# AdaLN modulation columns summed by TensorE transposes and ScalarE accumulation, and gate rows spread by broadcast transposes

A Trainium2 kernel in raw Bass, reviewed for correctness before it was run.

## The reference

~~~python
import jax, jax.numpy as jnp
from jax import lax
import numpy as np
D_MODEL = 1024
BATCH = 1
SEQ = 1024
DEPTH = 1
D_MIX = D_MODEL
C_CONV = D_MIX // 2
V_HEAD = 64
N_HEADS = (D_MIX - C_CONV) // V_HEAD
QK_NOPE = 64
QK_ROPE = 32
QK_HEAD = QK_NOPE + QK_ROPE
Q_LORA = D_MODEL // 4
KV_LORA = D_MODEL // 8
CONV_K = 31
CONV_PAD = CONV_K // 2
D_FF = 256 * ((8 * D_MODEL // 3 + 255) // 256)
N_MOD = 9
W_IN_COLS = 2 * C_CONV + Q_LORA + KV_LORA + QK_ROPE
ROPE_THETA = 10000.0
Q_BLOCK = 128
EPS = 1e-6
kernel_name = "hybrid_conv_mla_macaron_adaln_encoder"
def _rms(x):
    xf = x.astype(jnp.float32)
    return (xf * lax.rsqrt(jnp.mean(xf * xf, axis=-1, keepdims=True) + EPS)).astype(x.dtype)
def _layernorm(x, g, b):
    xf = x.astype(jnp.float32)
    mu = jnp.mean(xf, axis=-1, keepdims=True)
    var = jnp.mean(jnp.square(xf - mu), axis=-1, keepdims=True)
    return ((xf - mu) * lax.rsqrt(var + 1e-5)).astype(x.dtype) * g + b
def _modulate(x, shift, scale):
    return _rms(x) * (1 + scale[:, None, :]) + shift[:, None, :]
def _swiglu(x, w_gate, w_up, w_down):
    return (jax.nn.silu(x @ w_gate) * (x @ w_up)) @ w_down
def _rope(x, cos, sin):
    half = x.shape[-1] // 2
    x1, x2 = x[..., :half], x[..., half:]
    return jnp.concatenate([x1 * cos - x2 * sin, x2 * cos + x1 * sin], axis=-1)
def _attention(q, k, v):
    B, S, H, Dq = q.shape
    nb = S // Q_BLOCK
    qb = q.reshape(B, nb, Q_BLOCK, H, Dq).transpose(1, 0, 2, 3, 4)
    scale = Dq ** -0.5
    def one_block(qblk):
        s = jnp.einsum('bqhd,bkhd->bhqk', qblk, k, preferred_element_type=jnp.float32) * scale
        p = jax.nn.softmax(s, axis=-1).astype(v.dtype)
        return jnp.einsum('bhqk,bkhd->bqhd', p, v)
    o = lax.map(one_block, qb)
    return o.transpose(1, 0, 2, 3, 4).reshape(B, S, H * v.shape[-1])
def setup_inputs(seed: int = 0) -> dict:
    key = jax.random.key(seed)
    ks = jax.random.split(key, 24)
    def w(k, shape, fan_in):
        return jax.random.normal(k, shape, jnp.float32) * (fan_in ** -0.5)
    def gain(k, shape):
        return 1.0 + 0.01 * jax.random.normal(k, shape, jnp.float32)
    def bias(k, shape):
        return 0.01 * jax.random.normal(k, shape, jnp.float32)
    L = DEPTH
    return {
        "x": jax.random.normal(ks[0], (BATCH, SEQ, D_MODEL), jnp.float32),
        "c": jax.random.normal(ks[1], (BATCH, D_MODEL), jnp.float32),
        "positions": jnp.broadcast_to(jnp.arange(SEQ, dtype=jnp.int32), (BATCH, SEQ)),
        "w_ada": w(ks[2], (L, D_MODEL, N_MOD * D_MODEL), D_MODEL),
        "b_ada": bias(ks[3], (L, N_MOD * D_MODEL)),
        "ffn1_wg": w(ks[4], (L, D_MODEL, D_FF), D_MODEL),
        "ffn1_wu": w(ks[5], (L, D_MODEL, D_FF), D_MODEL),
        "ffn1_wd": w(ks[6], (L, D_FF, D_MODEL), D_FF),
        "w_in": w(ks[7], (L, D_MODEL, W_IN_COLS), D_MODEL),
        "g_q_lat": gain(ks[8], (L, Q_LORA)),
        "g_kv_lat": gain(ks[9], (L, KV_LORA)),
        "w_q_up": w(ks[10], (L, Q_LORA, N_HEADS * QK_HEAD), Q_LORA),
        "w_kv_up": w(ks[11], (L, KV_LORA, N_HEADS * (QK_NOPE + V_HEAD)), KV_LORA),
        "g_q_head": gain(ks[12], (L, QK_HEAD)),
        "g_k_head": gain(ks[13], (L, QK_HEAD)),
        "conv_w": w(ks[14], (L, CONV_K, 1, C_CONV), CONV_K),
        "conv_b": bias(ks[15], (L, C_CONV)),
        "g_conv_ln": gain(ks[16], (L, C_CONV)),
        "b_conv_ln": bias(ks[17], (L, C_CONV)),
        "w_out": w(ks[18], (L, D_MIX, D_MODEL), D_MIX),
        "ffn2_wg": w(ks[19], (L, D_MODEL, D_FF), D_MODEL),
        "ffn2_wu": w(ks[20], (L, D_MODEL, D_FF), D_MODEL),
        "ffn2_wd": w(ks[21], (L, D_FF, D_MODEL), D_FF),
        "g_final": gain(ks[22], (L, D_MODEL)),
    }
def reference(x, c, positions, w_ada, b_ada, ffn1_wg, ffn1_wu, ffn1_wd, w_in,
              g_q_lat, g_kv_lat, w_q_up, w_kv_up, g_q_head, g_k_head,
              conv_w, conv_b, g_conv_ln, b_conv_ln, w_out,
              ffn2_wg, ffn2_wu, ffn2_wd, g_final):
    B, S, _ = x.shape
    inv_freq = 1.0 / (ROPE_THETA ** (jnp.arange(0, QK_ROPE, 2, dtype=jnp.float32) / QK_ROPE))
    ang = positions.astype(jnp.float32)[..., None] * inv_freq
    cos = jnp.cos(ang)[:, :, None, :].astype(x.dtype)
    sin = jnp.sin(ang)[:, :, None, :].astype(x.dtype)
    sc = jax.nn.silu(c)
    h = x
    for i in range(DEPTH):
        mod = sc @ w_ada[i] + b_ada[i]
        (sh1, s1, g1, shm, smx, gm, sh2, s2, g2) = jnp.split(mod, N_MOD, axis=-1)
        h = h + 0.5 * g1[:, None, :] * _swiglu(_modulate(h, sh1, s1), ffn1_wg[i], ffn1_wu[i], ffn1_wd[i])
        n = _modulate(h, shm, smx)
        z = n @ w_in[i]
        o1 = 2 * C_CONV
        o2 = o1 + Q_LORA
        o3 = o2 + KV_LORA
        u, cq, ckv, kr = z[..., :o1], z[..., o1:o2], z[..., o2:o3], z[..., o3:]
        a = u[..., :C_CONV] * jax.nn.sigmoid(u[..., C_CONV:])
        a = lax.conv_general_dilated(a, conv_w[i], window_strides=(1,),
                                     padding=[(CONV_PAD, CONV_PAD)],
                                     dimension_numbers=('NWC', 'WIO', 'NWC'),
                                     feature_group_count=C_CONV) + conv_b[i]
        a = jax.nn.silu(_layernorm(a, g_conv_ln[i], b_conv_ln[i]))
        q = ((_rms(cq) * g_q_lat[i]) @ w_q_up[i]).reshape(B, S, N_HEADS, QK_HEAD)
        kv = ((_rms(ckv) * g_kv_lat[i]) @ w_kv_up[i]).reshape(B, S, N_HEADS, QK_NOPE + V_HEAD)
        k_nope, v = kv[..., :QK_NOPE], kv[..., QK_NOPE:]
        k_rope = jnp.broadcast_to(kr[:, :, None, :], (B, S, N_HEADS, QK_ROPE))
        k = jnp.concatenate([k_nope, k_rope], axis=-1)
        q = _rms(q) * g_q_head[i]
        k = _rms(k) * g_k_head[i]
        q = jnp.concatenate([q[..., :QK_NOPE], _rope(q[..., QK_NOPE:], cos, sin)], axis=-1)
        k = jnp.concatenate([k[..., :QK_NOPE], _rope(k[..., QK_NOPE:], cos, sin)], axis=-1)
        att = _attention(q, k, v)
        mix = jnp.concatenate([a, att], axis=-1) @ w_out[i]
        h = h + gm[:, None, :] * mix
        h = h + 0.5 * g2[:, None, :] * _swiglu(_modulate(h, sh2, s2), ffn2_wg[i], ffn2_wu[i], ffn2_wd[i])
        h = _rms(h) * g_final[i]
    return h
_drawn_inputs = setup_inputs
def setup_inputs(seed=0):
    import zlib
    import numpy as np
    out = dict(_drawn_inputs(seed))
    spreads = {}
    factors = {'b_ada': 4.855,
     'g_q_lat': 8.0,
     'g_kv_lat': 8.0,
     'g_q_head': 8.0,
     'g_k_head': 8.0,
     'conv_b': 8.0,
     'g_conv_ln': 8.0,
     'b_conv_ln': 8.0,
     'g_final': 5.628}
    for name, (base, spread) in spreads.items():
        noise = np.random.default_rng([zlib.crc32(name.encode()), seed]).standard_normal(out[name].shape)
        drawn = base * np.exp(spread * noise) if base else spread * noise
        out[name] = __import__('jax').numpy.asarray(drawn.astype(out[name].dtype))
    for name, factor in factors.items():
        out[name] = (out[name] * factor).astype(out[name].dtype)
    return out
~~~

## The kernel before

This version passed the check below.

Parts that the change does not touch are left out, as marked.

~~~python
from contextlib import ExitStack
import numpy as np
import concourse.bass as bass
from concourse import mybir
from concourse.alu_op_type import AluOpType as ALU
ACT = mybir.ActivationFunctionType
AX_X = mybir.AxisListType.X
F32 = mybir.dt.float32
F32R = mybir.dt.float32r
I32 = mybir.dt.int32
P = 128
HALF = 512
EPS = 1e-6
HI, LO = 0, 1
PASSES = ((HI, HI), (HI, LO), (LO, HI))
def build(nc, A, out):
    D = A["x"].shape[2]
    S = A["x"].shape[1]
    FF = A["ffn1_wg"].shape[2]
    KC = D // P
    NT = S // P
    NH = S // HALF
    THALF = NT // NH
    CPG = 2
    GROUPS = FF // (CPG * P)
    GW = CPG * P
    CH = A["conv_b"].shape[1]
    CONV_K = A["conv_w"].shape[1]
    QL, KVL = A["g_q_lat"].shape[1], A["g_kv_lat"].shape[1]
    QK = A["g_q_head"].shape[1]
    NHD = A["w_q_up"].shape[2] // QK
    VH = (D - CH) // NHD
    NOPE = A["w_kv_up"].shape[2] // NHD - VH
    ROPE = QK - NOPE
    W_IN_L = QL + KVL + ROPE
    N_MOD = A["w_ada"].shape[2] // D
# ... lines 37 to 45 left out
    CONV_PAD = CONV_K // 2
    INV_FREQ = [float(np.float32(1) / np.float32(np.float32(10000.0) ** np.float32(j / ROPE))) for j in range(0, ROPE, 2)]
    ROUND = 12582912.0
    TWO_PI = (6.28125, 0.0019354820251464844, 2 * np.pi - 6.28125 - 0.0019354820251464844)
    PI_IN = 3.1415925
    with ExitStack() as ctx:
        def sem(name):
            return ctx.enter_context(nc.semaphore(name))
        def region(size, *variants):
            made = []
            for v in variants:
                with ExitStack() as inner:
                    used = 0
                    for name, shape, dt in v:
                        used += int(np.prod(shape[1:])) * 4
                        made.append(inner.enter_context(nc.sbuf_tensor(name, shape, dt)))
                    assert used <= size, (v, used, size)
            ctx.enter_context(nc.sbuf_tensor(f"region_{made[0].name}", [P, size // 4], F32))
            return made
        def sb(name, shape, dt=F32):
            return ctx.enter_context(nc.sbuf_tensor(name, shape, dt))
        KB = 1024
        ident = sb("ident", [P, P])
        ones = sb("ones", [P, P])
        CC = CH // P
        V_BADA, V_C = 0, N_MOD * KC
        V_CB = V_C + KC
        V_LG, V_LB = V_CB + CC, V_CB + 2 * CC
        V_GQ, V_GKV = V_CB + 3 * CC, V_CB + 3 * CC + QL // P
        NV = V_GKV + KVL // P
# ... lines 76 to 83 left out
        NZ = W_IN_L // 2
        ACW = S + CONV_K + 1
        HC = KC // 2
        FORM = [P, 2, HC, HALF]
# ... lines 88 to 104 left out
        X = (xh, xl)
# ... lines 106 to 112 left out
        EX = (E0, E1)
# ... lines 114 to 122 left out
        CZ = (czh, czl)
# ... lines 124 to 128 left out
        BLOCK_KC = ((0, 1), (2, 3, 4), (5, 6, 7))
# ... lines 130 to 151 left out
        ps = ctx.enter_context(nc.psum_tensor("ps", [P, 8, HALF], F32))
        MISC = 7
        vec_in = sem("vec_in")
        x_in = [sem(f"x_in{t}") for t in range(NT)]
        ada_in = [sem(f"ada_in{n}") for n in range(2)]
        consts = sem("consts")
        vec_tr = sem("vec_tr")
        vec_ok = sem("vec_ok")
        silu_ok = sem("silu_ok")
        ada01_in = [[sem(f"ada_block{st}_in{half}") for half in range(2)] for st in range(3)]
        first_step, first_sum, first_col = sem("first_step"), sem("first_sum"), sem("first_col")
        acc_used = sem("acc_used")
        col_half = sem("col_half")
        mod_ok = sem("mod_ok")
        ada_step = sem("ada_step")
        row_src = sem("row_src")
        row_mm = sem("row_mm")
        row_ok = sem("row_ok")
        final_out = sem("final_out")
        h_dram = nc.dram_tensor("h_saved_rows", (P, NT, D), F32).ap()
        class Sems:
            pass
        sumsq, mean_sq, rms_inv, scaled = sem("sumsq"), sem("mean_sq"), sem("rms_inv"), sem("scaled")
        turned, modulated, x_hi, x_lo = sem("turned"), sem("modulated"), sem("x_hi"), sem("x_lo")
        class Norm:
            def __init__(self, before, banks, forms):
                self.tiles, self.units = before * NT, before * NH * KC
                self.banks = banks
# ... lines 180 to 196 left out
        TAIL = 3
        P_OUTS = THALF * (2 + 1 + 2 + 2 + 3 + 2)
        FORMS_1, FIRST_1 = 14 * (GROUPS - 1), 2 * (GROUPS - 1)
        IN_GLU = {"g_in": 32, "u_in": 32, "gu_hi": 8, "gu_lo": 8, "gu_mm": 8, "silu": 8, "mul": 8}
        GATE_UP = ("g_in", "u_in", "gu_hi", "gu_lo", "gu_mm", "silu", "mul")
        IN_A_FFN = {"g_in": 16 * GROUPS, "u_in": 16 * GROUPS, "gu_hi": 4, "gu_lo": 4, "gu_mm": 4, "silu": 4, "mul": 4,
# ... lines 203 to 214 left out
        def ffn_sems(n):
# ... lines 216 to 228 left out
            g.hid = nc.dram_tensor(f"ffn{n}_hidden", (7, GROUPS, P, HALF), F32).ap()
# ... lines 230 to 236 left out
        FINAL = 3 * NT
        gfin = XS[:, THALF + 2]
        LAST_TILE = NT - 1
        TAIL_SUM, TAIL_MEAN = slice(3 * NT + 1, 3 * NT + 2), slice(3 * NT + 2, 3 * NT + 3)
# ... lines 241 to 244 left out
        U = counts(ffn_sem, IN_A_FFN)
# ... lines 246 to 267 left out
        TAIL_SQUARE, TAIL_HALF = 1, 2
        TAIL_MEAN_OK = 1
        TAIL_READY, TAIL_SCALED, TAIL_GAINED, TAIL_AHEAD, TAIL_LAST = 5, 6, 7, 8, 11
        ROW_OUT = {THALF: 9, THALF + 1: 10, THALF + 2: 12, THALF + 3: 13}
# ... lines 272 to 276 left out
        def act_hi_gu(e, f, g, c, gate_free, ms=(0, 1)):
            for m in ms:
                raw = (rawg, rawu)[m]
                e.wait_ge(*(f.g_in, f.u_in)[m](g * 16 + 16))
                if m == 0 and gate_free is not None:
                    e.wait_ge(*f.gu_mm(gate_free))
                e.activation(W1[:, c, m, HI], raw[:, :, c * P:(c + 1) * P], ACT.Copy).then_inc(f.gu_hi.sem, 1)
        def dve_lo_gu(e, f, g, c, m):
            raw = (rawg, rawu)[m]
# ... lines 286 to 289 left out
        STEPS = [(0, 0), (0, 1), (1, 0), (1, 1)]
        FIRST_STEPS = [(0, 0), (1, 0), (0, 1), (1, 1)]
# ... lines 292 to 331 left out
        PRODUCTS_OF = 7
        K_P1, K_P2, K_P3, K_P6, K_P7, K_P5, K_P4 = range(PRODUCTS_OF)
        RIGHT = (B11, B21, B22, T2, T3, T1, T4)
        Q11, Q12, Q21, Q22 = range(4)
        FIRST_M = 2
        LAST_M = 2 * GROUPS - 1
        ROW_M = FIRST_M + 7
        RING = 8
        OUTS = ("C11", "U2", "V", "C22", "W", "C12", "C21")
        QUARTERS = ("C11", "C22", "C12", "C21")
        STORED_FROM = {"C11": A11, "C12": S1_, "C21": A12, "C22": A22}
        QUARTER = {"C11": Q11, "C12": Q12, "C21": Q21, "C22": Q22}
# ... lines 344 to 347 left out
        def quadrant(M, c, j):
            return (rawg, rawu)[M % 2][:, j * HC:(j + 1) * HC, c * P:(c + 1) * P]
        def summed(n):
            return sums[:, n].rearrange("p (k j) -> p k j", j=P)
        def left_source(M, k):
# ... lines 353 to 356 left out
        def dve_first_sum(e, f, n, s):
# ... lines 358 to 363 left out
            if need:
                e.wait_ge(*f.w_sum(need))
            e.tensor_tensor(summed(s), a, b, op).then_inc(f.w_sum.sem, 1)
        def pool_sums(e, f, n, M):
            a11, a12, a21, a22 = (quadrant(M, c, j) for c in range(2) for j in range(2))
# ... lines 369 to 371 left out
            for s, (a, b, op, need, freed) in enumerate(((a21, a22, ALU.add, 0, K_P5), (summed(0), a11, ALU.subtract, 1, K_P6),
# ... lines 373 to 376 left out
                if need:
                    e.wait_ge(*f.w_sum(done + need))
                e.tensor_tensor(summed(s), a, b, op).then_inc(f.w_sum.sem, 1)
        def act_left_hi(e, f, M, k):
            src, need = left_source(M, k)
# ... lines 382 to 397 left out
        LAST_READ = {K_P2: "C11", K_P6: "U2", K_P7: "V", K_P5: "W", K_P4: "C21", K_P3: "C12"}
# ... lines 399 to 493 left out
        HIDDEN_AT = {A11: HID[:, Q11], A12: HID[:, Q21], S1_: HID[:, Q12], S2_: base[:, 6], S4_: base[:, 7], S3_: base[:, 5],
                     A22: HID[:, Q22]}
        MADE_BY_SUM = {S3_: 1, S1_: 2, S2_: 3, S4_: 4}
        GATED_AS = {A11: "C11", A12: "C21", A22: "C22"}
# ... lines 498 to 504 left out
        DOWN_STEPS = 7 * GROUPS
# ... lines 506 to 653 left out
        RESULTS_AT = {(J_P5, 3): (("C11", 0), ("C11", 1)), (J_P5, 4): (("C11", 2), ("C11", 3)), (J_P5, 5): (("C11*", 0), ("C11*", 1)),
# ... lines 655 to 665 left out
        P_ORDER = tuple(r for at_step in RESULTS_AT.values() for r in at_step if r[0][-1] != "+") + tuple(
            (w, t) for t in range(THALF) for w in ("C21", "C21*"))
        P_ORDER_OF = {r: n + 1 for n, r in enumerate(P_ORDER)}
# ... lines 669 to 694 left out
        def down_bank_free(e, f, j, t):
# ... lines 696 to 698 left out
            elif j == J_P2:
                if t == 0:
                    e.wait_ge(*f.w_out(out_made(LAST_M, "C21")))
                if t == 3:
                    e.wait_ge(mod_ok, N_MOD - 1)
            elif j == J_P5:
                e.wait_ge(*f.p_first(t + 1))
# ... lines 706 to 735 left out
        def act_scale_row(e, n, t):
            e.wait_ge(rms_inv, n.tiles + t + 1)
            e.activation(n.rows(t), H[:, t], ACT.Copy, scale=stat[:, 2 * NT + t:2 * NT + t + 1]).then_inc(scaled, 1)
        def act_norm(e, n, shift, scale, ready, before_unit, before_rows, before_second=None):
            for t in range(THALF):
# ... lines 741 to 758 left out
        T_ORDER = (T1, T3, T2, T4)
# ... lines 760 to 772 left out
        def act_hi_t(e, n, p):
            for i, (to, src) in enumerate(zip(T_ORDER, t_source(n, p))):
                e.wait_ge(t_add, n.t_forms + 4 * p + i + 1)
                e.activation(to[:, HI, p], src, ACT.Copy).then_inc(t_hi, 1)
        def dve_lo_t(e, n, p):
            for i, (to, src) in enumerate(zip(T_ORDER, t_source(n, p))):
                e.wait_ge(t_hi, n.t_forms + 4 * p + i + 1)
                e.tensor_tensor(to[:, LO, p], src, to[:, HI, p].bitcast(F32), ALU.subtract).then_inc(t_lo, 1)
        BY_FORM = (2, 1, 0, 3)
        def act_hi_late(e, n, i):
            for p in (2, 3):
                e.wait_ge(t_add, n.t_forms + 4 * p + i + 1)
                e.activation(T_ORDER[i][:, HI, p], t_source(n, p)[i], ACT.Copy).then_inc(t_hi, 1)
        def dve_lo_late(e, n, place):
            i = BY_FORM[place]
# ... lines 788 to 799 left out
        def pe_turn_unit(e, n, u):
# ... lines 801 to 806 left out
            for j in range(THALF):
                mm = e.transpose(ps[:, banks[i % len(banks)], j * P:(j + 1) * P],
                                 n.rows(h * THALF + j)[:, kc * P:(kc + 1) * P], ident[:])
            mm.then_inc(turned, 1)
        def modulated_at(n, u):
            h, i, kc = n.place(u)
# ... lines 813 to 815 left out
        def act_modulate(e, n, shift, scale, u):
            h, i, kc = n.place(u)
            e.wait_ge(turned, n.units + u + 1)
            if not n.forms and u >= 2:
                e.wait_ge(x_lo, n.units + u - 1)
            e.activation(modulated_at(n, u), ps[:, n.banks[h][i % len(n.banks[h])]], ACT.Identity,
                         bias=modc[:, shift * KC + kc:shift * KC + kc + 1],
                         scale=modc[:, scale * KC + kc:scale * KC + kc + 1]).then_inc(modulated, 1)
        def dve_cut_x(e, n, units):
            for u in units:
# ... lines 826 to 832 left out
        def sp_ada_piece(e, v, kc):
            if v == G1 and kc < 2:
                e.wait_ge(*fs[0].gu_mm(4))
            else:
                e.wait_ge(ada_step, v * KC + kc - 1)
            e.dma_start(ada_raw[:, kc % 2], ada_d[:, kc, v * D:(v + 1) * D]).then_inc(ada_in[kc % 2], 16)
        def dve_ada_piece(e, v, kc, src=None):
# ... lines 840 to 842 left out
            if kc == 0:
                if not isinstance(v, int) or v > SHM:
                    e.wait_ge(mod_ok, v - 1)
                elif v == SHM:
                    e.wait_ge(col_half, 2)
                elif v > 0:
                    e.wait_ge(acc_used, v)
                e.tensor_scalar(ada_acc[:], src, silu_c[:, kc:kc + 1], None, ALU.mult).then_inc(ada_step, 1)
            else:
                e.wait_ge(ada_step, v * KC + kc)
                e.scalar_tensor_tensor(out=ada_acc[:], in0=src, scalar=silu_c[:, kc:kc + 1], in1=ada_acc[:],
                                       op0=ALU.mult, op1=ALU.add).then_inc(ada_step, 1)
        BLOCKS = len(BLOCK_KC)
        FIRST_SMALL = 16 * 7
        REST_BANK = 3
        def acc_of(st):
            return ada_raw[:, st % 2, 0:2 * P * len(BLOCK_KC[st])]
        def dve_block_step(e, st, c):
# ... lines 861 to 872 left out
            if n == BLOCKS * KC - 1:
                ins.then_inc(ada_step, 2 * KC)
            else:
                ins.then_inc(first_step, 1)
        def pe_block_sum(e, st):
            if st < BLOCKS - 1:
                e.wait_ge(first_step, (st + 1) * KC)
            else:
                e.wait_ge(ada_step, 2 * KC)
            for v in range(2):
                for j, kc in enumerate(BLOCK_KC[st]):
# ... lines 884 to 888 left out
            else:
                mm.then_inc(acc_used, 2)
        def dve_block_column(e, st):
            if st < BLOCKS - 1:
                e.wait_ge(first_sum, st + 1)
            else:
                e.wait_ge(acc_used, 2)
            kcs = slice(BLOCK_KC[st][0], BLOCK_KC[st][-1] + 1)
            of_block = [x[:, 0:2 * KC].rearrange("p (v k) -> p v k", k=KC)[:, :, kcs] for x in (modc, ps[:, MISC], vect)]
            ins = e.tensor_tensor(*of_block, ALU.add)
            if st < BLOCKS - 1:
                ins.then_inc(first_col, 1)
            else:
                ins.then_inc(mod_ok, 2)
        def pe_gate1_half(e, h):
            if h == 0:
                e.wait_ge(ada_step, G1 * KC + KC)
                e.wait_ge(mod_ok, 2)
            else:
                e.wait_ge(col_half, h)
            e.matmul(ps[:, MISC], ones[:], ada_acc[:, h * HALF:(h + 1) * HALF], start=True, stop=True).then_inc(acc_used, 1)
        def pe_ada_sum(e, v):
            e.wait_ge(ada_step, v * KC + KC)
            if v == SHM:
                e.wait_ge(col_half, 2)
            else:
                e.wait_ge(mod_ok, v - 1)
            for j in range(KC):
                mm = e.matmul(ps[:, MISC, j:j + 1], ada_acc[:, j * P:(j + 1) * P], ones[:, 0:1], start=True, stop=True)
            mm.then_inc(acc_used, 2)
        def dve_ada_column(e, v):
            e.wait_ge(acc_used, 2 * v)
            cols = slice(v * KC, (v + 1) * KC)
            e.tensor_tensor(modc[:, cols], ps[:, MISC, 0:KC], vect[:, cols], ALU.add).then_inc(mod_ok, 1)
        def dve_gate1_row(e, h):
            e.wait_ge(acc_used, 2 * G1 + h - 1)
            half = grow[:, h * HALF:(h + 1) * HALF]
            e.tensor_tensor(half, ps[:, MISC], half, ALU.add).then_inc(col_half, 1)
        def dve_row_diag(e, v, row=grow):
            e.tensor_tensor(row[:].rearrange("p (k j) -> p k j", k=KC), ident[:].unsqueeze(1).broadcast_to([P, KC, P]),
                            modc[:, v * KC:(v + 1) * KC].unsqueeze(2).broadcast_to([P, KC, P]), ALU.mult).then_inc(row_src, 1)
        ROW_BANKS = (MISC, 4)
        def pe_row(e, r, row=grow):
            e.wait_ge(row_src, r + 1)
            for h in range(2):
                mm = e.matmul(ps[:, ROW_BANKS[h]], ones[:], row[:, h * HALF:(h + 1) * HALF], start=True, stop=True)
            mm.then_inc(row_mm, 1)
        def dve_row_copy(e, r, row=grow):
            e.wait_ge(row_mm, r + 1)
            for h in range(2):
                e.tensor_copy(row[:, h * HALF:(h + 1) * HALF], ps[:, ROW_BANKS[h]]).then_inc(row_ok, 1)
        def dve_half_row(e, f):
            e.tensor_scalar(grow[:], grow[:], 0.5, None, ALU.mult).then_inc(f.row_half.sem, 1)
        def ada_of(f, g):
            v = G1 + g - 2
            return v if f is fs[0] and 2 <= g and v < N_MOD else None
        def made_in(f, g):
            return ada_of(f, g - 1)
        def sp_load_rows(e, rows, tiles):
            for t in tiles:
                e.dma_start(H[:, t], rows[:, t]).then_inc(x_in[t], 16)
        def sp_ffn(e, f, w, rows):
# ... lines 951 to 962 left out
            if f is fs[0]:
                e.wait_ge(*f.gu_mm(4))
                e.dma_start(grow[:], A["b_ada"][:, G1 * D:(G1 + 1) * D].broadcast_to([P, D])).then_inc(g1_in, 16)
            else:
                e.wait_ge(t_lo, 8 * HC)
# ... lines 968 to 998 left out
        LAST_STORES = {4: (A22,), 6: (S3_, S1_), 7: (S2_, A12), 8: (S4_,)}
# ... lines 1000 to 1042 left out
        def act_hi_x(e, n, u):
            h, i, kc = n.place(u)
            e.wait_ge(modulated, n.units + u + 1)
            e.activation(x_form(h, kc, HI), modulated_at(n, u), ACT.Copy).then_inc(x_hi, 1)
        def dve_lo_x(e, n, u):
            h, i, kc = n.place(u)
            e.wait_ge(x_hi, n.units + u + 1)
            e.tensor_tensor(x_form(h, kc, LO), modulated_at(n, u), x_form(h, kc, HI).bitcast(F32), ALU.subtract).then_inc(x_lo, 1)
        def act_start(e, f, n):
# ... lines 1052 to 1054 left out
            def weights(c, m):
                e.wait_ge(*(f.g_in, f.u_in)[m](16))
                e.activation(W1[:, c, m, HI], (rawg, rawu)[m][:, :, c * P:(c + 1) * P], ACT.Copy).then_inc(f.gu_hi.sem, 1)
            def units(several):
                for u, after in zip(several, several[1:] + (None,)):
# ... lines 1060 to 1064 left out
            def block(st):
                if st < BLOCKS - 1:
                    e.wait_ge(first_col, st + 1)
                else:
                    e.wait_ge(mod_ok, 2)
                units(BLOCK_KC[st])
            square(0)
# ... lines 1072 to 1103 left out
        def dve_start(e, f, n):
# ... lines 1105 to 1117 left out
            e.wait_ge(vec_tr, 2)
            e.tensor_copy(vect[:, V_CB:NV], ps[:, REST_BANK, V_CB:NV]).then_inc(vec_ok, 1)
            e.wait_ge(small_in, FIRST_SMALL)
            e.tensor_scalar(gains[0:QK, 0:1], gains[0:QK, 0:1], float(QK) ** -0.5, None, ALU.mult).then_inc(vec_ok, 1)
# ... lines 1122 to 1169 left out
        def pe_start(e, f, n):
# ... lines 1171 to 1189 left out
            def turn_second(i):
                if i == HC - 1:
                    e.wait_ge(mod_ok, 2)
                elif i < HC:
                    e.wait_ge(modulated, n.units + KC - 2 + i)
# ... lines 1195 to 1221 left out
        def act_ffn(e, f, n):
            if f is fs[1]:
                act_first_group(e, f, n)
            for M in range(FIRST_M, LAST_M + 1):
                gate = M % 2 == 0
                for k in range(PRODUCTS_OF):
                    if k == 0 and not gate:
                        act_gate(e, f, M - 1, "C21")
                    if k == 1:
                        act_first(e, f, M)
                    if gate and k == 2:
                        act_gate(e, f, M, "C11")
                    if gate and k == 6:
                        act_gate(e, f, M, "C22")
                        act_gate(e, f, M, "C12")
                    if M < LAST_M:
                        act_left_hi(e, f, M + 1, k)
                    elif k == PRODUCTS_OF - 1:
                        for n in range(4):
                            act_cut(e, f, n)
        def dve_first_group(e, f, n):
            dve_hidden(e, f, 0)
            dve_cut_x(e, n, range(KC, 2 * KC))
            dve_hidden(e, f, 1)
            for p in (0, 1):
                dve_t(e, n, p)
            for p in (0, 1):
                dve_lo_t(e, n, p)
            dve_hidden(e, f, 2)
            dve_left_lo(e, f, FIRST_M, K_P1)
# ... lines 1252 to 1255 left out
            dve_hidden(e, f, 3)
            for p in (2, 3):
                dve_lo_t(e, n, p)
            for k in range(K_P6, PRODUCTS_OF):
                dve_left_lo(e, f, FIRST_M, k)
        def dve_ffn(e, f, n):
            (dve_start_group if f is fs[0] else dve_first_group)(e, f, n)
            for M in range(FIRST_M, LAST_M + 1):
                g, m = divmod(M, 2)
                pieces = {(0, 3): (0,), (0, 4): (1,), (0, 5): (2,), (0, 6): (3,), (1, 0): (4,), (1, 1): (5,), (1, 2): (6,),
                          (1, 3): (7,)} if ada_of(f, g) is not None else {}
                for k in range(PRODUCTS_OF):
                    made = made_in(f, g) if m == 0 and k in (1, 2, 3) else None
                    if made == G1 and k < 3:
                        if k == 1:
                            e.wait_ge(g1_in, 16)
                        dve_gate1_row(e, k - 1)
                        if k == 2:
                            e.wait_ge(col_half, 2)
                            dve_half_row(e, f)
                    elif made not in (None, G1) and k == 3:
                        dve_ada_column(e, made)
                    if f is fs[1] and M == ROW_M:
                        if k == 0:
                            dve_row_diag(e, G2)
                        elif k == 2:
                            dve_row_copy(e, 1)
                            e.wait_ge(row_ok, 4)
                            dve_half_row(e, f)
                    if k == 0 and M > FIRST_M:
                        dve_out(e, f, M - 1, "C21")
                    for what in ((), (), ("C11",), (), ("U2",), ("V",), ("C22", "W", "C12"))[k]:
                        dve_out(e, f, M, what)
                    if M < LAST_M:
                        dve_left_lo(e, f, M + 1, k)
                    elif k >= 4:
                        dve_cut(e, f, k - 4)
                    for kc in pieces.get((m, k), ()):
                        dve_ada_piece(e, ada_of(f, g), kc)
            dve_out(e, f, LAST_M, "C21")
            e.wait_ge(*f.row_half(1))
        def pool_ffn(e, f, n):
            if f is fs[1]:
                pool_sums(e, f, n, FIRST_M)
            for M in range(FIRST_M, LAST_M + 1):
                if M < LAST_M:
                    pool_sums(e, f, n, M + 1)
                if M == FIRST_M:
                    pool_hidden_sums(e, f, n, 0, (0, 1))
                elif M % 2 == 0:
# ... lines 1306 to 1312 left out
            pool_gated(e, f, LAST_M, "C21")
            pool_hidden_sums(e, f, n, GROUPS - 1, (1,))
        def pe_ffn(e, f, n):
            for M in range(FIRST_M, LAST_M + 1):
                g, m = divmod(M, 2)
                made = made_in(f, g)
                for k in range(PRODUCTS_OF):
                    if f is fs[1] and M == ROW_M and product_bank(M, k) == ROW_BANKS[1]:
                        e.wait_ge(row_ok, 4)
                    pe_product(e, f, n, M, k)
                    if m == 0 and k < 2 and made == G1:
                        pe_gate1_half(e, k)
                    elif (m, k) == (0, 1) and made is not None:
                        pe_ada_sum(e, made)
                    if f is fs[1] and M == ROW_M and k == 1:
                        e.wait_ge(*f.w_out(out_made(ROW_M - 1, "V")))
                        pe_row(e, 1)
        NU = 2 * NH
        TURNS = NHD // 2
        AUG = QK + 1
        def at(i, m):
            return (i + m // NU, m % NU)
        def pe_max(e, i, m, p, start=False):
            i, m = at(i, m)
            hp, h = divmod(m, NH)
            t = h * THALF + p
            if start:
                if p < 2:
                    e.wait_ge((qk_hi, qk_lo)[p], 3 - p)
# ... lines 1342 to 1351 left out
        def dve_max(e, i, m, p, start=False):
# ... lines 1353 to 1355 left out
            e.tensor_reduce(negmax[:, m % 2, p:p + 1], ps[:, b:b + NH].rearrange("p b k -> p (b k)"), AX_X, ALU.max,
                            negate=True).then_inc(s_max, 1)
        def pe_max_row(e, i, m, first=False):
            i, m = at(i, m)
# ... lines 1360 to 1369 left out
        def act_max(e, i, m):
            i, m = at(i, m)
            hp, h = divmod(m, NH)
            e.wait_ge(m_row, i * 4 + (m + 1))
            e.activation(qkT[QK:AUG, hp, 0, HI, h * HALF:(h + 1) * HALF], ps[0:1, MISC], ACT.Copy).then_inc(m_ok, 1)
        def pe_scores(e, i, m, p):
            hp, h = divmod(m, NH)
# ... lines 1377 to 1404 left out
        def act_pv_copy(e, i, m):
            e.wait_ge(pv_mm, i * 4 + m)
            if not (isinstance(i, int) and i == 0 and m == 1):
                e.wait_ge(pv_out, i * 4 + (m - 1))
            e.activation(grow[:, 0:HALF], ps[:, 6], ACT.Copy).then_inc(pv_copied, 1)
        def dve_pv_recip(e, i, m, third):
            if third == 0:
                e.wait_ge(pv_copied, i * 4 + m)
            a, b = ((0, 192), (192, 352), (352, HALF))[third]
            e.reciprocal(grow[0:VH, HALF + a:HALF + b], grow[VH:2 * VH, a:b]).then_inc(pv_rec, 1)
        def dve_pv_scale(e, i, m):
            hp, h = (m - 1) % NU // NH, (m - 1) % NH
            chunk = i if m >= 1 else i - 1
            e.wait_ge(pv_rec, i * 12 + 3 * m)
            dst = att[hp * VH:(hp + 1) * VH, bass.ds(chunk, 1), h * HALF:(h + 1) * HALF].rearrange("p a q -> p (a q)")
            e.tensor_tensor(dst, grow[0:VH, 0:HALF], grow[0:VH, HALF:D], ALU.mult).then_inc(pv_out, 1)
        def act_v(e, i, hp, first=False):
            hd = i * 2 + hp
# ... lines 1423 to 1426 left out
        FIRST_HEAD = (0, 2, 1, 3)
        FIRST_BANKS = (3, 2, MISC, 6)
# ... lines 1429 to 1457 left out
        LATE = NT - 3
# ... lines 1459 to 1502 left out
        CT = TURNS - 1
        TT = (CONV_K - 1) // CT
        PRODUCTS = ((2, 1, 2, 1), (0, 1, 2, 1))
# ... lines 1506 to 1523 left out
        DTT = 4
        DT = CONV_K - DTT * CT
# ... lines 1526 to 1542 left out
        def pe_ln_mean(e, h):
# ... lines 1544 to 1547 left out
            else:
                e.wait_ge(ln_mean, CC)
            e.matmul(ps[:, MISC], ones[:], pp[:, 0, h * HALF:(h + 1) * HALF], start=True, stop=True).then_inc(ln_mm, 1)
        def dve_ln_mean(e, h):
            e.wait_ge(ln_mm, h + 1)
# ... lines 1553 to 1586 left out
        WO_HI_AT = {(1, 3): (0,), (2, 0): (1,), (2, 2): (2,), (3, 0): (3,), (3, 1): (4,), (3, 2): (5,)}
        WO_LO_AT = {(1, 3): (0,), (2, 0): (1,), (2, 2): (2,), (3, 0): (3,), (3, 1): (4,), (3, 2): (5,)}
# ... lines 1589 to 1617 left out
        MB = 3
# ... lines 1619 to 1783 left out
        def _(e):
# ... lines 1785 to 1857 left out
            for t in range(NT):
# ... lines 1859 to 1865 left out
                if t >= 1:
                    e.wait_ge(z_sq, 2 * t)
                e.activation(tmp[:, 0, 0:QL], b[:, 0:QL], ACT.Square, accum_out=zstat[:, t:t + 1]).then_inc(z_sq, 1)
                e.activation(tmp[:, 1, 0:KVL], b[:, QL:QL + KVL], ACT.Square, accum_out=zstat[:, NT + t:NT + t + 1])\
                    .then_inc(z_sq, 1)
            e.wait_ge(z_sq, 2 * NT)
            sigmoid(4)
            for v in range(6):
                e.wait_ge(z_turned, v + 1)
                c, h = divmod(v, 2)
                e.activation(CZ[HI][:, c, h * HALF:(h + 1) * HALF], ps[:, 4 + v % 3], ACT.Copy).then_inc(z_hi, 1)
            sigmoid(5)
            e.wait_ge(up_scaled, QL // P)
            e.activation(wq[:, HI], wqr[:, :, 0:NHD * QK], ACT.Copy).then_inc(up_hi, 1)
            e.wait_ge(up_scaled, QL // P + 1)
            e.activation(wkv[:, HI], wkr, ACT.Copy).then_inc(up_hi, 1)
            sigmoid(6)
            sigmoid(7)
            e.wait_ge(z_rstd, 2)
            e.wait_ge(*U.mul(8))
            for t in range(NT):
# ... lines 1887 to 1898 left out
                kv = ps[:, b + 2:b + 4].rearrange("p b (h d) -> p (b h) d", d=NOPE + VH)
                e.activation(kn[:, t], kv[:, :, 0:NOPE], ACT.Copy, scale=zstat[:, 5 * NT + t:5 * NT + t + 1]).then_inc(kn_out, 1)
                e.activation(vn[:, t], kv[:, :, NOPE:NOPE + VH], ACT.Copy, scale=zstat[:, 5 * NT + t:5 * NT + t + 1])\
                    .then_inc(up_out, 1)
# ... lines 1903 to 1911 left out
            for u in range(4):
                act_head_unit(e, 0, 0, u, True)
                if u == 1:
                    e.activation(stat[:, 3 * NT:3 * NT + 1], ones[:, 0:1], ACT.Exp)
            e.activation(qkT[QK:AUG, :, 1, HI], ones[QK:AUG, 0:1].unsqueeze(2).broadcast_to([1, 2, S]), ACT.Copy).then_inc(k_ones, 1)
            for n in products(0, 0, 1):
                act_prod(e, 0, n, True)
# ... lines 1919 to 1963 left out
            def final_square(t):
                e.wait_ge(*f.added(t + 1))
                if t >= 2:
                    e.wait_ge(sumsq, FINAL + t - 1)
                e.activation(XS[:, THALF + t % 2], H[:, t], ACT.Square, accum_out=stat[:, t:t + 1]).then_inc(sumsq, 1)
            def final_starts(j, g):
                if (j, g) == (J_P7, 8):
# ... lines 1971 to 1978 left out
            e.wait_ge(sumsq, FINAL + THALF)
            e.activation(XS[:, THALF + 1, HALF:D], H[:, LAST_TILE, HALF:D], ACT.Square, accum_out=stat[:, TAIL_SUM]).then_inc(tail_act, 1)
            final_square(THALF)
            e.wait_ge(tail_act, TAIL_SQUARE)
# ... lines 1983 to 1985 left out
            e.wait_ge(sumsq, FINAL + NT - 2)
            e.activation(XS[:, THALF + 1, 0:HALF], H[:, LAST_TILE, 0:HALF], ACT.Square, accum_out=stat[:, LAST_TILE:NT]).then_inc(sumsq, 1)
            e.wait_ge(tail_dve, TAIL_GAINED)
            e.wait_ge(rms_inv, FINAL + NT)
# ... lines 1990 to 1992 left out
        def _(e):
            e.wait_ge(vec_tr, 1)
            e.tensor_copy(vect[:, 0:V_CB], ps[:, MISC, 0:V_CB]).then_inc(vec_ok, 2)
            e.wait_ge(vec_ok, 2)
            scale_cols = vect[:, S1 * KC:(S1 + 1) * KC]
# ... lines 1998 to 2002 left out
            dve_ffn(e, f, n)
            e.wait_ge(mod_ok, N_MOD - 1)
            for v in (SMX, S2):
                e.tensor_scalar(modc[:, v * KC:(v + 1) * KC], modc[:, v * KC:(v + 1) * KC], 1.0, None, ALU.add)\
                    .then_inc(mod_ok, 1)
            n = ns[1]
            def mixer_starts(j, g):
# ... lines 2010 to 2047 left out
            RH = ROPE // 2
# ... lines 2049 to 2070 left out
            e.wait_ge(*U.mul(4))
            e.wait_ge(cs_ok, 1)
            dve_tap0(e, 0, conv)
            dve_tap0(e, 1, conv)
            dve_conv(e, 1, 14)
            glu(4)
            for v in range(6):
                e.wait_ge(z_hi, v + 1)
                c, h = divmod(v, 2)
                tok = slice(h * HALF, (h + 1) * HALF)
                e.tensor_tensor(CZ[LO][:, c, tok], ps[:, 4 + v % 3], CZ[HI][:, c, tok].bitcast(F32), ALU.subtract)\
                    .then_inc(z_lo, 1)
            dve_row_diag(e, GM, gm_row)
            e.wait_ge(up_in[0], 16)
            for c in range(QL // P):
                w = wqr[:, c, 0:NHD * QK]
                e.tensor_scalar(w, w, vect[:, V_GQ + c:V_GQ + c + 1], None, ALU.mult).then_inc(up_scaled, 1)
            e.wait_ge(up_in[1], 16)
            e.tensor_scalar(wkr, wkr, vect[:, V_GKV:V_GKV + 1], None, ALU.mult).then_inc(up_scaled, 1)
            glu(5)
            e.wait_ge(up_hi, 1)
            e.tensor_tensor(wq[:, LO], wqr[:, :, 0:NHD * QK], wq[:, HI].bitcast(F32), ALU.subtract).then_inc(up_lo, 1)
            e.wait_ge(up_hi, 2)
            e.tensor_tensor(wkv[:, LO], wkr, wkv[:, HI].bitcast(F32), ALU.subtract).then_inc(up_lo, 1)
            dve_conv(e, 14, DT)
# ... lines 2096 to 2117 left out
            def rotate_q(t, stage):
# ... lines 2119 to 2122 left out
                if stage == 0:
                    e.tensor_tensor(rot, rot, grot[:, 0:1].broadcast_to([P, NHD, ROPE]), ALU.mult).then_inc(rot_step, 1)
                elif stage == 1:
                    e.wait_ge(rot_step, 3 * t + 1)
# ... lines 2127 to 2248 left out
            def tail_ahead():
                t = THALF - 1
                e.wait_ge(*f.p_out(p_made("V", t)))
                e.tensor_tensor(ub(t), ub(t), grow[:, 0:HALF], ALU.mult).then_inc(tail_dve, 1)
                e.wait_ge(tail_act, TAIL_SQUARE)
                e.tensor_tensor(H[:, LAST_TILE, HALF:D], H[:, LAST_TILE, HALF:D], gfin[:, HALF:D], ALU.mult).then_inc(tail_dve, 1)
                e.wait_ge(tail_dve, TAIL_SCALED)
                e.tensor_tensor(tail, tail, ub(t), ALU.add).then_inc(tail_dve, 1)
            def tail_rest():
                t = THALF - 1
                wait_product(e, f, J_P4, t)
                e.wait_ge(tail_dve, TAIL_AHEAD)
                e.tensor_tensor(ub(t), bank_of(J_P4, t), grow[:, 0:HALF], ALU.mult).then_inc(tail_dve, 1)
                e.wait_ge(tail_dve, TAIL_LAST)
                e.tensor_tensor(tail, tail, ub(t), ALU.add).then_inc(f.added.sem, 1)
# ... lines 2264 to 2276 left out
        def _(e):
            e.wait_ge(consts, 5)
            e.wait_ge(vec_in, 16 * 2)
            e.transpose(ps[:, MISC, 0:V_CB], vec[0:V_CB], ident[0:V_CB, 0:V_CB]).then_inc(vec_tr, 1)
            e.wait_ge(small_in, FIRST_SMALL)
            e.transpose(ps[:, REST_BANK, 0:NV], vec[0:NV], ident[0:NV, 0:NV]).then_inc(vec_tr, 1)
            e.wait_ge(vec_ok, 2)
            f, n = fs[0], ns[0]
# ... lines 2285 to 2298 left out
            def small_turns():
                e.wait_ge(small_in, FIRST_SMALL + 32)
                e.wait_ge(pos_ok, 1)
                for c in range(CC):
                    e.transpose(ps[:, MISC, 64 + 32 * c:64 + 32 * c + CONV_K], cwr[0:CONV_K, c * P:(c + 1) * P],
                                ident[0:CONV_K, 0:CONV_K])
                e.transpose(ps[:, MISC, 0:NT], posf[:], ident[0:NT, 0:NT]).then_inc(pos_ok, 1)
            pe_gateup(e, U, n, 0, first=True, after={2: small_turns}, bank_free=last_rows_read)
            e.wait_ge(wl_lo, 2)
# ... lines 2308 to 2317 left out
            def turn_latents():
                e.wait_ge(z_sq, 2 * NT)
                for v in range(6):
                    c, h = divmod(v, 2)
                    if v >= 3:
                        e.wait_ge(z_lo, v - 2)
                    for k in range(THALF):
                        mm = e.transpose(ps[:, 4 + v % 3, k * P:(k + 1) * P], zz[:, h * THALF + k, c * P:(c + 1) * P],
                                         ident[:])
                    mm.then_inc(z_turned, 1)
            pe_gateup(e, U, n, 1, after={0: turn_latents})
            e.wait_ge(z_lo, 6)
            pe_row(e, 0, gm_row)
            e.wait_ge(up_lo, 2)
            e.wait_ge(*U.mul(8))
            for t in range(NT):
                b = 4 * (t % 2)
                if t == 1:
                    e.wait_ge(row_ok, 2)
                if t >= 2:
                    e.wait_ge(up_out, 2 * t - 2)
                tok = slice(t * P, (t + 1) * P)
                for h in range(2):
                    k = 0
                    for c in range(QL // P):
# ... lines 2343 to 2415 left out
_INS = ["x", "c", "positions", "w_ada", "b_ada", "ffn1_wg", "ffn1_wu", "ffn1_wd", "w_in", "g_q_lat", "g_kv_lat",
        "w_q_up", "w_kv_up", "g_q_head", "g_k_head", "conv_w", "conv_b", "g_conv_ln", "b_conv_ln", "w_out",
        "ffn2_wg", "ffn2_wu", "ffn2_wd", "g_final"]
def kernel(**inputs):
# ... lines 2420 to 2423 left out
    for name in _INS:
        a = np.ascontiguousarray(inputs[name])
        arrays[f"in_{name}"] = a
        A[name] = nc.dram_tensor(f"in_{name}", a.shape, mybir.dt.from_np(a.dtype), kind="ExternalInput").ap()
    out = nc.dram_tensor("out", inputs["x"].shape, F32, kind="ExternalOutput").ap()
# ... lines 2429 to 2432 left out
~~~

## The change

The modulation vectors after the first gate were reduced over partitions by eight matmuls against a column of ones. The change transposes `ada_acc` into the `MISC` bank four blocks at a time and lets ScalarE add along the free axis with `accum_out` into `modc`, so that DVE only adds the bias. The gate rows GM and G2 are made by transposing a broadcast `modc` column directly, which drops the DVE diagonal product and its semaphore `row_src`. Column work on DVE moves to product 5 to give TensorE and ScalarE time to finish both halves.

~~~diff
--- before.py
+++ after.py
@@ -163,9 +163,9 @@
         acc_used = sem("acc_used")
         col_half = sem("col_half")
         mod_ok = sem("mod_ok")
         ada_step = sem("ada_step")
-        row_src = sem("row_src")
+        ada_half = sem("ada_half")
         row_mm = sem("row_mm")
         row_ok = sem("row_ok")
         final_out = sem("final_out")
         h_dram = nc.dram_tensor("h_saved_rows", (P, NT, D), F32).ap()
@@ -906,33 +906,43 @@
                 e.wait_ge(mod_ok, 2)
             else:
                 e.wait_ge(col_half, h)
             e.matmul(ps[:, MISC], ones[:], ada_acc[:, h * HALF:(h + 1) * HALF], start=True, stop=True).then_inc(acc_used, 1)
-        def pe_ada_sum(e, v):
-            e.wait_ge(ada_step, v * KC + KC)
-            if v == SHM:
-                e.wait_ge(col_half, 2)
+        def pe_ada_turn(e, v, h):
+            if h == 0:
+                e.wait_ge(ada_step, v * KC + KC)
+                if v == SHM:
+                    e.wait_ge(col_half, 2)
+                else:
+                    e.wait_ge(mod_ok, v - 1)
             else:
-                e.wait_ge(mod_ok, v - 1)
-            for j in range(KC):
-                mm = e.matmul(ps[:, MISC, j:j + 1], ada_acc[:, j * P:(j + 1) * P], ones[:, 0:1], start=True, stop=True)
-            mm.then_inc(acc_used, 2)
+                e.wait_ge(ada_half, 2 * (v - SHM) + 1)
+            for j in range(HC):
+                at = (h * HC + j) * P
+                mm = e.transpose(ps[:, MISC, j * P:(j + 1) * P], ada_acc[:, at:at + P], ident[:])
+            mm.then_inc(acc_used, 1)
+        def act_ada_sum(e, v, h):
+            e.wait_ge(acc_used, 2 * v - 1 + h)
+            for j in range(HC):
+                col = v * KC + h * HC + j
+                turned = ps[:, MISC, j * P:(j + 1) * P]
+                summed = e.activation(turned, turned, ACT.Copy, accum_out=modc[:, col:col + 1])
+            summed.then_inc(ada_half, 1)
         def dve_ada_column(e, v):
-            e.wait_ge(acc_used, 2 * v)
+            e.wait_ge(ada_half, 2 * (v - SHM) + 2)
             cols = slice(v * KC, (v + 1) * KC)
-            e.tensor_tensor(modc[:, cols], ps[:, MISC, 0:KC], vect[:, cols], ALU.add).then_inc(mod_ok, 1)
+            e.tensor_tensor(modc[:, cols], modc[:, cols], vect[:, cols], ALU.add).then_inc(mod_ok, 1)
         def dve_gate1_row(e, h):
             e.wait_ge(acc_used, 2 * G1 + h - 1)
             half = grow[:, h * HALF:(h + 1) * HALF]
             e.tensor_tensor(half, ps[:, MISC], half, ALU.add).then_inc(col_half, 1)
-        def dve_row_diag(e, v, row=grow):
-            e.tensor_tensor(row[:].rearrange("p (k j) -> p k j", k=KC), ident[:].unsqueeze(1).broadcast_to([P, KC, P]),
-                            modc[:, v * KC:(v + 1) * KC].unsqueeze(2).broadcast_to([P, KC, P]), ALU.mult).then_inc(row_src, 1)
         ROW_BANKS = (MISC, 4)
-        def pe_row(e, r, row=grow):
-            e.wait_ge(row_src, r + 1)
+        def pe_row(e, v):
+            e.wait_ge(mod_ok, N_MOD - 1)
             for h in range(2):
-                mm = e.matmul(ps[:, ROW_BANKS[h]], ones[:], row[:, h * HALF:(h + 1) * HALF], start=True, stop=True)
+                for j in range(HC):
+                    col = v * KC + h * HC + j
+                    mm = e.transpose(ps[:, ROW_BANKS[h], j * P:(j + 1) * P], modc[:, col:col + 1].broadcast_to([P, P]), ident[:])
             mm.then_inc(row_mm, 1)
         def dve_row_copy(e, r, row=grow):
             e.wait_ge(row_mm, r + 1)
             for h in range(2):
@@ -1235,8 +1245,10 @@
                         act_gate(e, f, M, "C22")
                         act_gate(e, f, M, "C12")
                     if M < LAST_M:
                         act_left_hi(e, f, M + 1, k)
+                        if gate and k in (2, 3) and made_in(f, M // 2) not in (None, G1):
+                            act_ada_sum(e, made_in(f, M // 2), k - 2)
                     elif k == PRODUCTS_OF - 1:
                         for n in range(4):
                             act_cut(e, f, n)
         def dve_first_group(e, f, n):
@@ -1264,22 +1276,18 @@
                 g, m = divmod(M, 2)
                 pieces = {(0, 3): (0,), (0, 4): (1,), (0, 5): (2,), (0, 6): (3,), (1, 0): (4,), (1, 1): (5,), (1, 2): (6,),
                           (1, 3): (7,)} if ada_of(f, g) is not None else {}
                 for k in range(PRODUCTS_OF):
-                    made = made_in(f, g) if m == 0 and k in (1, 2, 3) else None
-                    if made == G1 and k < 3:
+                    made = made_in(f, g) if m == 0 and k < 6 else None
+                    if made == G1 and 0 < k < 3:
                         if k == 1:
                             e.wait_ge(g1_in, 16)
                         dve_gate1_row(e, k - 1)
                         if k == 2:
                             e.wait_ge(col_half, 2)
                             dve_half_row(e, f)
-                    elif made not in (None, G1) and k == 3:
-                        dve_ada_column(e, made)
                     if f is fs[1] and M == ROW_M:
-                        if k == 0:
-                            dve_row_diag(e, G2)
-                        elif k == 2:
+                        if k == 2:
                             dve_row_copy(e, 1)
                             e.wait_ge(row_ok, 4)
                             dve_half_row(e, f)
                     if k == 0 and M > FIRST_M:
@@ -1289,8 +1297,10 @@
                     if M < LAST_M:
                         dve_left_lo(e, f, M + 1, k)
                     elif k >= 4:
                         dve_cut(e, f, k - 4)
+                    if made not in (None, G1) and k == 5:
+                        dve_ada_column(e, made)
                     for kc in pieces.get((m, k), ()):
                         dve_ada_piece(e, ada_of(f, g), kc)
             dve_out(e, f, LAST_M, "C21")
             e.wait_ge(*f.row_half(1))
@@ -1321,13 +1331,13 @@
                         e.wait_ge(row_ok, 4)
                     pe_product(e, f, n, M, k)
                     if m == 0 and k < 2 and made == G1:
                         pe_gate1_half(e, k)
-                    elif (m, k) == (0, 1) and made is not None:
-                        pe_ada_sum(e, made)
+                    elif m == 0 and k in (1, 2) and made not in (None, G1):
+                        pe_ada_turn(e, made, k - 1)
                     if f is fs[1] and M == ROW_M and k == 1:
                         e.wait_ge(*f.w_out(out_made(ROW_M - 1, "V")))
-                        pe_row(e, 1)
+                        pe_row(e, G2)
         NU = 2 * NH
         TURNS = NHD // 2
         AUG = QK + 1
         def at(i, m):
@@ -2079,9 +2089,8 @@
                 c, h = divmod(v, 2)
                 tok = slice(h * HALF, (h + 1) * HALF)
                 e.tensor_tensor(CZ[LO][:, c, tok], ps[:, 4 + v % 3], CZ[HI][:, c, tok].bitcast(F32), ALU.subtract)\
                     .then_inc(z_lo, 1)
-            dve_row_diag(e, GM, gm_row)
             e.wait_ge(up_in[0], 16)
             for c in range(QL // P):
                 w = wqr[:, c, 0:NHD * QK]
                 e.tensor_scalar(w, w, vect[:, V_GQ + c:V_GQ + c + 1], None, ALU.mult).then_inc(up_scaled, 1)
@@ -2326,9 +2335,9 @@
                                          ident[:])
                     mm.then_inc(z_turned, 1)
             pe_gateup(e, U, n, 1, after={0: turn_latents})
             e.wait_ge(z_lo, 6)
-            pe_row(e, 0, gm_row)
+            pe_row(e, GM)
             e.wait_ge(up_lo, 2)
             e.wait_ge(*U.mul(8))
             for t in range(NT):
                 b = 4 * (t % 2)
~~~

## The check

The check is the build for the chip, then a run in the instruction-level simulator with its race detector on. The run must end, and the outputs must be finite and agree with the reference within bounds. The ways it can end:

A. it passes
B. a data race: two accesses to the same memory (SBUF, PSUM or DRAM) that nothing orders, a PSUM bank conflict among them
C. a semaphore race: a wait that different increments can meet, or an increment or clear that is not ordered with a wait and can change what the wait sees
D. deadlock or hang: instructions wait on each other for ever, whether the build finds the cycle, the simulator stops, or the run times out
E. NaN or inf turns up in an output or on the way
F. wrong values: finite, but they differ from the reference by more than the check allows
G. a read of memory that was never written or still holds another tile's data, or an access out of bounds
H. the build refuses the kernel: no space, an operand or instruction that the hardware rules do not allow, or a check of the builder such as low-precision accumulation
I. the chip stops the program with an error

## The review, before the run

**Order on DVE around `ada_acc` and `mod_ok` (highest risk).** `dve_ada_column` used to run at `k == 3`, ahead of that step's pieces. It now runs under `if made not in (None, G1) and k == 5`. The table of pieces is unchanged: `(0, 3): (0,)` still starts the next vector at `k == 3` of the same even M. `dve_ada_piece` is untouched too. For `kc == 0` and `v > SHM` it does `e.wait_ge(mod_ok, v - 1)`.

With numbers: `GROUPS` is 11 and `ada_of` gives v = g for g from 2 to 8.
- Group 2 makes the pieces of v=2 (G1).
- Group 3 makes those of v=3 (SHM). Their `kc == 0` waits on `col_half` 2, which `dve_gate1_row` supplies at k=1 and 2, earlier on DVE. This is fine.
- Group 4, M=8, m=0: `ada_of` is 4 and `made_in` is 3. At k=3 DVE reaches `dve_ada_piece(e, 4, 0)` and waits for `mod_ok >= 3`.

The only increments of `mod_ok` in view are:
- 2 from the last `dve_block_column`;
- 1 from each `dve_ada_column` for v=3..8;
- 2 after `dve_ffn`.

The later waits on `N_MOD - 1` (8 = 2 + 6) agree with that list. So `mod_ok` stands at 2, and the third increment comes from `dve_ada_column(e, 3)` at k=5 of the same M, later on the same in-order engine. DVE waits for itself. No other engine raises `mod_ok`.

TensorE and ScalarE can finish both halves of v=3 and bring `ada_half` to 2, but that does not release DVE. TensorE and ScalarE then run out of DVE's outputs and stop as well. Dropping the wait would not be a cure: the piece overwrites `ada_acc`, which `pe_ada_turn` may still be reading. The column would have to precede the piece, or the pieces would have to start later.

**Counts of the new semaphores.** `acc_used` is 2 after the blocks and 4 after the two gate halves. For v=3 the turns raise it to 5 and 6, which matches `2 * v - 1 + h`. `ada_half` gains two per vector. The second turn waits for `2 * (v - SHM) + 1` and the column for `+ 2`. Both are exact, and each semaphore has one incrementing engine.

**Bank `MISC`.** The first turn waits for `col_half` 2 or `mod_ok` v-1, so the earlier reader is done. The second turn waits for `ada_half`, so ScalarE has left the bank. ScalarE waits for `acc_used` before its in-place activation. Only the last of the four activations increments, which relies on in-order completion on ScalarE. That is a small doubt for the race detector.

**`modc`.** ScalarE writes the columns, then DVE adds `vect` in place after `ada_half`. The columns of different v are disjoint. Safe.

**Gate rows.** `pe_row` waits for `mod_ok` 8. For GM, the preceding `z_lo` 6 covers the readers of bank 4 (`z_lo` itself waits on `z_hi`). For G2, the `w_out` wait on the previous "V" remains. `row_mm` still counts one per row, and the visible uses of `row_src` are all removed.

**Shapes and rules.** Four 128-column fp32 transposes fill one 2 KiB bank, as the Trainium skill's PSUM page allows. A stationary or moving operand of step 0 along the free axis keeps the partitions in dim 0. Each transpose of the broadcast column puts `modc[n, col]` on every partition, which is the wanted row.

**Numerics.** Accumulation is fp32 over 128 terms and the transposes by the identity only move values. No concern.

**Least trust:** the move of `dve_ada_column` to k=5 against the piece at `(0, 3)`.

Chances: A 3%, B 3%, C 1%, D 90%, E 0%, F 1%, G 1%, H 1%, I 0%.
Forecast: D.

## The result

The version deadlocked.

~~~text
DeadlockException: Deadlock detected!
simulate(): machine quiescent with 33 timeline(s) still parked — deadlock:
  core 0 I-11362: parked on DeviceAcquire { device: Engine { engine: PE, component: WAIT_STAGE }, role: OTHER, parts: DeviceParts { mask: 65535, mode: 0 } }
  core 0 I-11362: parked on SemWait { wait: SyncWait { sync_type: semaphore, id: 152, ant_name: Some("ffn_w_out"), wait_mode: sem_ge_imm, wait_value: Some(48), wait_reg: None }, receive_overhead_ns: 29 }
  core 0 I-11363: parked on DeviceAcquire { device: Engine { engine: PE, component: WAIT_STAGE }, role: OTHER, parts: DeviceParts { mask: 65535, mode: 0 } }
  core 0 I-11364: parked on DeviceAcquire { device: Engine { engine: PE, component: WAIT_STAGE }, role: OTHER, parts: DeviceParts { mask: 65535, mode: 0 } }
  core 0 I-11365: parked on DeviceAcquire { device: Engine { engine: PE, component: WAIT_STAGE }, role: OTHER, parts: DeviceParts { mask: 65535, mode: 0 } }
  core 0 I-11366: parked on DeviceAcquire { device: Engine { engine: PE, component: WAIT_STAGE }, role: OTHER, parts: DeviceParts { mask: 65535, mode: 0 } }
  core 0 I-11367: parked on DeviceAcquire { device: Engine { engine: PE, component: WAIT_STAGE }, role: OTHER, parts: DeviceParts { mask: 65535, mode: 0 } }
  core 0 I-11368: parked on DeviceAcquire { device: Engine { engine: PE, component: WAIT_STAGE }, role: OTHER, parts: DeviceParts { mask: 65535, mode: 0 } }
  core 0 I-11369: parked on DeviceAcquire { device: Engine { engine: PE, component: WAIT_STAGE }, role: OTHER, parts: DeviceParts { mask: 65535, mode: 0 } }
  core 0 I-1411: parked on SemWait { wait: SyncWait { sync_type: semaphore, id: 149, ant_name: Some("ffn_w_lo"), wait_mode: sem_ge_imm, wait_value: Some(55), wait_reg: None }, receive_overhead_ns: 35 }
  core 0 I-1413: parked on DeviceAcquire { device: Engine { engine: Pool, component: WAIT_STAGE }, role: OTHER, parts: DeviceParts { mask: 65535, mode: 0 } }
  core 0 I-184: parked on SemWait { wait: SyncWait { sync_type: semaphore, id: 127, ant_name: Some("ada_step"), wait_mode: sem_ge_imm, wait_value: Some(33), wait_reg: None }, receive_overhead_ns: 0 }
  core 0 I-3100: parked on SemWait { wait: SyncWait { sync_type: semaphore, id: 15
~~~

## The repair

A later version passed the same check. Against the failing version:

~~~diff
--- before.py
+++ after.py
@@ -836,19 +836,19 @@
             else:
                 e.wait_ge(ada_step, v * KC + kc - 1)
             e.dma_start(ada_raw[:, kc % 2], ada_d[:, kc, v * D:(v + 1) * D]).then_inc(ada_in[kc % 2], 16)
         def dve_ada_piece(e, v, kc, src=None):
             if src is None:
                 src = ada_raw[:, kc % 2]
                 e.wait_ge(ada_in[kc % 2], (v - 2) * (16 * KC // 2) + (kc // 2) * 16 + 16)
             if kc == 0:
                 if not isinstance(v, int) or v > SHM:
-                    e.wait_ge(mod_ok, v - 1)
+                    e.wait_ge(acc_used, 2 * v - 2)
                 elif v == SHM:
                     e.wait_ge(col_half, 2)
                 elif v > 0:
                     e.wait_ge(acc_used, v)
                 e.tensor_scalar(ada_acc[:], src, silu_c[:, kc:kc + 1], None, ALU.mult).then_inc(ada_step, 1)
             else:
                 e.wait_ge(ada_step, v * KC + kc)
                 e.scalar_tensor_tensor(out=ada_acc[:], in0=src, scalar=silu_c[:, kc:kc + 1], in1=ada_acc[:],
                                        op0=ALU.mult, op1=ALU.add).then_inc(ada_step, 1)
@@ -1233,27 +1233,27 @@
             if f is fs[1]:
                 act_first_group(e, f, n)
             for M in range(FIRST_M, LAST_M + 1):
                 gate = M % 2 == 0
                 for k in range(PRODUCTS_OF):
                     if k == 0 and not gate:
                         act_gate(e, f, M - 1, "C21")
                     if k == 1:
                         act_first(e, f, M)
+                    if gate and k in (1, 2) and made_in(f, M // 2) not in (None, G1):
+                        act_ada_sum(e, made_in(f, M // 2), k - 1)
                     if gate and k == 2:
                         act_gate(e, f, M, "C11")
                     if gate and k == 6:
                         act_gate(e, f, M, "C22")
                         act_gate(e, f, M, "C12")
                     if M < LAST_M:
                         act_left_hi(e, f, M + 1, k)
-                        if gate and k in (2, 3) and made_in(f, M // 2) not in (None, G1):
-                            act_ada_sum(e, made_in(f, M // 2), k - 2)
                     elif k == PRODUCTS_OF - 1:
                         for n in range(4):
                             act_cut(e, f, n)
         def dve_first_group(e, f, n):
             dve_hidden(e, f, 0)
             dve_cut_x(e, n, range(KC, 2 * KC))
             dve_hidden(e, f, 1)
             for p in (0, 1):
                 dve_t(e, n, p)
~~~

## Which parts matter

Each of these was run through the same check:

- only the part of the repair at lines 845 to 845 (from `e.wait_ge(mod_ok, v - 1)`) of the failing version: passed the check
- only the part of the repair at lines 1242 to 1242 (from `if gate and k == 2:`) of the failing version: failed with a data race ("RaceCondition: Single-core race (core 0) / READ(ps) without proper synchronization with prior op WRITE(ps) which is Activation instruction #151, but this READ is only synchronized with Activation instructions through #150. / Prior Instruction I-3077 : ACT Activation wait:S[acc_used]>=6 out=[dt.float32@ps_set+3584:[[4096, 128], [1, 128]], dt.float32@modc_set+28:[[72, 128], [1, 1]]] in=[dt.float32@ps_set+3584:[[4096, 128], [1, 128]], 0, 1, 0] func=ActivationFunctionType.Copy ")
- only the part of the repair at lines 1249 to 1250 (from `if gate and k in (2, 3) and made_in(f, M // 2) not in (None, G1):`) of the failing version: deadlocked, as before

## Why

**The fault.** The change moved one call on DVE past a wait that needs that call. Both are reached from `dve_ffn`, in the same trip and on the same engine.

The waiter comes first in DVE's instruction order. The pieces table still holds `(0, 3): (0,)`, so the next vector starts at `k == 3`. For `kc == 0` and `v > SHM`, `dve_ada_piece` executes `e.wait_ge(mod_ok, v - 1)`.

The holder comes later. `dve_ada_column`, which raises `mod_ok`, now runs under `if made not in (None, G1) and k == 5:`. Before the change it ran at `k == 3`, above the piece loop in the body.

**The trip.** `FIRST_M = 2` and `g, m = divmod(M, 2)`. `ada_of` gives v = g, and `made_in` gives the vector of the group before.
- Group 3, M=6: the first piece of v=3 waits on `col_half` 2. `dve_gate1_row` supplies that at k=1 and k=2, so the pieces run.
- Group 4, M=8, k=3: piece (4, 0) waits for `mod_ok >= 3`. The last block column left it at 2. The third increment is `dve_ada_column(e, 3)`, two products later on DVE.

DVE therefore waits for an instruction behind itself.

**The message.** `ada_step` parked at 33 fits `v * KC + kc - 1` with v=4, kc=2, in `sp_ada_piece`. After v=3 the semaphore stands at 32, and piece (4, 0) would have made it 33.

The other two named waits fit as well, taking seven increments per M from M=2 and a start at zero; the lines that set this are left out.
- `ffn_w_lo` 55 is K_P5 of M=9 (7·7 + 6). DVE makes it at M=8, k=5, and has reached 53.
- `ffn_w_out` 48 is C12 of M=8 (6·7 + 6), which DVE makes at k=6.

All three wait for DVE work at or behind the parked piece.

**The repair.** Line 845 alone, `e.wait_ge(acc_used, 2 * v - 2)`, passed the check. It is a cure, because it names the real hazard. The piece overwrites `ada_acc`, and the last reader of `ada_acc` is the second transpose batch of the previous vector.

For v=4 the value is 6: 2 from the blocks, 2 from the gate halves and 2 from the turns of v=3. Each turn's increment sits on its last transpose. The order on `MISC` and `modc` still rests on the `mod_ok` and `ada_half` waits in `pe_ada_turn` and `dve_ada_column` and on the `acc_used` wait in `act_ada_sum`.

**The other lines.** Moving `act_ada_sum` to products 1 and 2 is not needed.
- Inserting the new call alone leaves the old one in place, so `act_ada_sum` is issued twice for each half. The race it reports names a write to bank 7 (3584 = 7·512) and `modc` column 28, which is v=3, h=1, j=0. It belongs to that half-applied state and says nothing of the deadlock.
- Deleting the old call alone leaves nothing to raise `ada_half`. That version could not finish even without the original fault.

**Not settled.** The printed log breaks off before any DVE wait on `mod_ok`, so the parked instruction itself is inferred. The reader in the race run is not named either.

## On a chip

The same instruction order would hang on a chip: the Trainium skill's PSUM page says the VectorE queue is strict FIFO, and its page on debugging hangs lists unsatisfiable semaphore waits among the causes. The wait and its only supplier are in one stream, with the wait first. No chip run is shown.

## The review in hindsight

The review was right, and the deciding step was to set the moved call against the unmoved table with numbers: "DVE reaches `dve_ada_piece(e, 4, 0)` and waits for `mod_ok >= 3`", while the third increment comes "at k=5 of the same M, later on the same in-order engine". The listing of every increment of `mod_ok` in view closed the escape through another engine. The log's `ada_step` 33 falls on exactly that vector.

One real flaw is in the remedy. The review wrote that "The column would have to precede the piece, or the pieces would have to start later." It had itself just named what the wait protects, `ada_acc` against `pe_ada_turn`. Those transposes already signal `acc_used`, so a third way was visible: keep both calls where they are and wait on `acc_used` instead. The run of line 845 alone passed in that form.

The doubt over only the last of four activations incrementing `ada_half` did not come true: the run with line 845 alone passed with that code unchanged.

## What to carry to other kernels

When a call that increments a semaphore is moved later in an engine's stream, list every wait on that semaphore in the same stream and check that none that needs this increment now comes first. Do this with the loop's real indices, since the first vectors may take other branches and run clean.

Where a wait stands in for a hazard on a buffer, check whether it can name the last readers of that buffer rather than a later step that happens to follow them, and check what else the old wait ordered before replacing it. Here `acc_used` covered the reuse of `ada_acc` without needing the column.

A single part of a repair that moves a call can fail for its own reason, by doubling or dropping the call, so such a run does not by itself test the original fault.
